# A change to a kernel

A Trainium2 kernel in Tile. Each change is traced through the code before it is run; then its result is given, and at the end why.

## The inputs

From the reference program:

~~~python
D_MODEL = 2048
BATCH = 1
SEQ = 1024
DEPTH = 1
GRID_W = 64
CTX_LEN = 256
ROWS_PER_CHUNK = 2
CHUNK = ROWS_PER_CHUNK * GRID_W
D_MIX = D_MODEL
W_A = D_MIX // 2
HEAD_DIM_A = 128
N_HEADS_A = W_A // HEAD_DIM_A
W_B = D_MIX - W_A
S5_CH = 16
S5_GROUPS = W_B // S5_CH
S5_STATE = 64
N_DIR = 2
IN_COLS = 3 * W_A + 2 * W_B
ALPHA = (2.0 * DEPTH) ** 0.25
OUT_INIT_SCALE = (8.0 * DEPTH) ** -0.25
LN_EPS = 1e-6
F32 = jnp.float32
kernel_name = "hybrid_gmlp_s5_parallel_heads_deepnorm"
_first_inputs = setup_inputs
_narrow_inputs = setup_inputs
~~~

The reference program's inputs, by name, type and shape:

~~~text
x: float32 [1, 1024, 2048]
c: float32 [1, 2048]
ctx: float32 [1, 256, 2048]
c_ctx: float32 [2048]
w_ada: float32 [1, 2048, 6144]
b_ada: float32 [1, 6144]
w_in: float32 [1, 2048, 5120]
sgu_ln_g: float32 [1, 1024]
sgu_ln_b: float32 [1, 1024]
w_spatial: float32 [1, 8, 128, 128]
b_spatial: float32 [1, 8, 128]
s5_lam_re: float32 [1, 2, 64, 64]
s5_lam_im: float32 [1, 2, 64, 64]
s5_log_step: float32 [1, 2, 64]
s5_b_re: float32 [1, 2, 64, 64, 16]
s5_b_im: float32 [1, 2, 64, 64, 16]
s5_c_re: float32 [1, 2, 64, 16, 64]
s5_c_im: float32 [1, 2, 64, 16, 64]
s5_d: float32 [1, 1024]
w_glu: float32 [1, 1024, 1024]
b_glu: float32 [1, 1024]
w_out: float32 [1, 2048, 2048]
ln_g: float32 [1, 2048]
ln_b: float32 [1, 2048]
~~~

## The kernel

This version passes the check below. Parts that the changes do not touch are left out, as marked.

~~~python
import math
from contextlib import ExitStack
import numpy as np
import concourse.bass as bass
import concourse.tile as tile
from concourse import mybir
from concourse.masks import make_identity
FT = mybir.dt.float32
FR = mybir.dt.float32r
I32 = mybir.dt.int32
AF = mybir.ActivationFunctionType
OP = mybir.AluOpType
AX = mybir.AxisListType
G = 64
GU = 2
# ... lines 16 to 18 left out
NK = KC + KL
def dap(t, offset, ap):
    return bass.AP(tensor=t.tensor, offset=t.offset + offset, ap=[list(a) for a in ap])
# ... lines 22 to 28 left out
class S5:
    def __init__(self, nc, ins, dram, ident):
        self.nc, self.ins, self.d, self.ident = nc, ins, dram, ident
# ... lines 32 to 54 left out
    def tables(self, pool, psum):
# ... lines 56 to 64 left out
        for _ in range(4):
# ... lines 66 to 86 left out
        sn, sh = s("sn"), s("sh")
        nc.scalar.activation(sn, ra, AF.Sin)
        nc.scalar.activation(sh, ra, AF.Sin, scale=0.5)
# ... lines 90 to 97 left out
        v.scalar_tensor_tensor(q, sh, 2.0, sh, op0=OP.mult, op1=OP.mult)
# ... lines 99 to 108 left out
        for lo, n_, by in ((2, 1, 1), (3, 2, 2), (5, 4, 4)):
            b = [x[:, None, by].to_broadcast([128, n_, 64]) if n_ > 1 else x[:, by:by + 1] for x in (pr, pi)]
            self.cmul(v, pr[:, lo:lo + n_], pi[:, lo:lo + n_], pr[:, 1:1 + n_], pi[:, 1:1 + n_], b[0], b[1],
# ... lines 112 to 135 left out
        def square(r, i):
            v.tensor_mul(a, r, i)
            v.scalar_tensor_tensor(b, i, -2.0, i, op0=OP.mult, op1=OP.mult)
            v.tensor_scalar(r, b, 1.0, None, op0=OP.add)
            v.tensor_scalar(i, a, 2.0, None, op0=OP.mult)
        def unit(r, i):
# ... lines 142 to 144 left out
            v.tensor_scalar(a, a, -0.5, 1.5, op0=OP.mult, op1=OP.add)
            v.tensor_mul(r, r, a)
            v.tensor_mul(i, i, a)
        for _ in range(3):
# ... lines 149 to 163 left out
        tp = tab[:, :, 0:20].rearrange("p g (r i) -> p i r g", r=2)
# ... lines 165 to 168 left out
        v.tensor_copy(tp[0:64, 0:9, 0], pr[0:64])
        v.tensor_copy(tp[64:128, 1:10, 0], pr[64:128, ::-1])
        v.tensor_scalar(tp[0:64, 0:9, 1], pi[0:64], -1.0, None, op0=OP.mult)
        v.tensor_scalar(tp[64:128, 1:10, 1], pi[64:128, ::-1], -1.0, None, op0=OP.mult)
        yield
        for h in range(2):
            gs = slice(32 * h, 32 * h + 32)
            bt = pool.tile([128, 32, 2, 16], FT, name="bt", tag="scr", bufs=2)
            nc.sync.dma_start(bt, ins["b_dp"][:, gs])
            f_ = [x[:, gs].unsqueeze(2).to_broadcast([128, 32, 16]) for x in (fr, fi)]
            w = [x.rearrange("p a g -> p (a g)")[:, 0:512].rearrange("p (g c) -> p g c", c=16) for x in (t1, t2)]
            self.cmul(v, tab[:, gs, 20:36], tab[:, gs, 36:52], f_[0], f_[1], bt[:, :, 0], bt[:, :, 1], w[0], w[1])
            for _ in range(3):
                yield
        nc.sync.dma_start(d["tab"][:, :, 0:FA], tab)
        yr, yi = (pool.tile([128, 16, 64], FT, name=x, tag="scr", bufs=2) for x in ("yr", "yi"))
        def powers(r, i, n_):
# ... lines 186 to 190 left out
            while m < n_:
# ... lines 192 to 195 left out
                bb = [x[:, None].to_broadcast([128, w_, 64]) for x in (er, ei)]
# ... lines 197 to 199 left out
                for _ in range(w_ // 2):
                    yield
        yield from powers(yr, yi, 16)
        yield
        for ri, y in enumerate((yr, yi)):
# ... lines 205 to 209 left out
        yield from powers(yr, yi, 10)
        yield
        for ri, x in enumerate((yr, yi)):
# ... lines 213 to 219 left out
        bc = [x[:, None].to_broadcast([128, 8, 64]) for x in (gr, gi)]
        self.cmul(v, qr, qi, pr[:, :8], pi[:, :8], bc[0], bc[1], t1[:, :8], t2[:, :8])
        yield "sync"
        for ri, qq in enumerate((qr, qi)):
            ps = psum([128, 4, 128])
            for k in range(4):
                nc.tensor.transpose(ps[:, k], qq[:, 2 * k:2 * k + 2].rearrange("p a g -> p (a g)"), self.ident)
            yield
            st = pool.tile([128, 4, 128], FT, name="pft", bufs=2)
            nc.scalar.activation(st, ps, AF.Copy)
            for dd in range(2):
                for a_ in range(2):
# ... lines 232 to 237 left out
                    nc.scalar.dma_start(dap(d["pf"], o, [[256, 64], [st_k, 4], [1, 64]]),
                                        st[a_ * 64:a_ * 64 + 64, :, dd * 64:dd * 64 + 64])
            yield
        yield
    def setup(self, pool, psum):
# ... lines 243 to 245 left out
        for i in range(2):
            b = pool.tile([128, GU, 2, 34], FT, name=f"bblk{i}", bufs=1)
            nc.vector.memset(b, 0.0)
            self.bb.append(b)
# ... lines 250 to 253 left out
        self.st = {}
    def t(self, shape, name, bufs=None):
        return self.pool.tile(shape, FT, name=name, bufs=bufs)
    def load(self, u):
# ... lines 258 to 260 left out
        z = self.st[u] = dict(g0=g0, n=n)
# ... lines 262 to 267 left out
        nc.sync.dma_start(z["pf"][:, :n].rearrange("p g r q -> p (g r q)"),
                          dap(d["pf"], g0 * 256, [[G * 256, 8], [0, 16], [1, n * 256]]))
        nc.sync.dma_start(z["bb"][:, :n].rearrange("p g r q -> p (g r q)"),
                          dap(ins["b_c"], g0 * 256, [[0, 8], [G * 256, 16], [1, n * 256]]))
    def load_u(self, u):
        nc, d = self.nc, self.d
        z = self.st[u]
        g0, n = z["g0"], z["n"]
        z["u"] = self.t([128, GU, NK], "uu")
        nc.sync.dma_start(z["u"][:, :n], dap(d["ub"], g0 * 128 * NK, [[NK, 128], [128 * NK, n], [1, NK]]))
    def make_t(self, u):
        z = self.st[u]
# ... lines 280 to 284 left out
        P = [z["tab"][:, :n, 10 * k:10 * k + 10].unsqueeze(3).to_broadcast([128, n, 10, 16]) for k in range(2)]
        C = [z["c"][:, :n, k][:, :, None].to_broadcast([128, n, 10, 16]) for k in range(2)]
        e.tensor_mul(tr[:, :n], P[0], C[0])
        e.tensor_mul(w[:, :n], P[1], C[1])
        e.tensor_add(tr[:, :n], tr[:, :n], w[:, :n])
        e.tensor_mul(ti[:, :n], P[1], C[0])
        e.tensor_mul(w[:, :n], P[0], C[1])
# ... lines 292 to 296 left out
    def make_e(self, u):
        z = self.st[u]
# ... lines 299 to 303 left out
        X = [z["tab"][:, :n, 53 + 26 * k:63 + 26 * k].unsqueeze(3).to_broadcast([128, n, 10, 16]) for k in range(2)]
        Y = [z["tab"][:, :n, 63 + 26 * k:79 + 26 * k][:, :, None].to_broadcast([128, n, 10, 16]) for k in range(2)]
# ... lines 306 to 311 left out
    def make_w(self, u):
        z = self.st[u]
# ... lines 314 to 326 left out
    def pe_z(self, u):
        nc = self.nc
        z = self.st[u]
        n = z["n"]
        ps = self.psum([128, 512])
        b = z["bblk"]
        for q in range(n):
            o = ps[32 * q:32 * q + 32]
            for k, T in enumerate((z["tr"], z["ti"])):
                nc.tensor.matmul(o[:, 0:160], b[:, q, k, 1:33], T[:, q].rearrange("p i c -> p (i c)"),
                                 start=(k == 0), stop=False, skip_group_check=True)
            for k, T in enumerate((z["tr"], z["ti"])):
                nc.tensor.matmul(o[:, 0:16], b[64:128, q, k, 0:32], T[64:128, q, 9],
                                 start=False, stop=(k == 1), skip_group_check=True)
        z["zps"] = ps
    def evac_z(self, u):
        nc, d = self.nc, self.d
        z = self.st[u]
# ... lines 345 to 347 left out
        ps = z["zps"]
        nc.vector.scalar_tensor_tensor(zs[:R, 0:16], self.eye[:R], self.dsk[:R, u:u + 1], ps[:R, 0:16],
                                       op0=OP.mult, op1=OP.add)
        nc.scalar.activation(zs[:R, 16:160], ps[:R, 16:160], AF.Copy)
        nc.scalar.dma_start(dap(d["z5"], g0 * 32 * 144, [[144, R], [1, 144]]), zs[:R, 0:144])
    def load_k(self, u):
        nc, d = self.nc, self.d
        z = self.st[u]
        n, g0 = z["n"], z["g0"]
        z["k"] = self.t([128, GU, 128], "uk")
        for g in range(n):
            nc.sync.dma_start(z["k"][:, g], dap(d["z5"], (g0 + g) * 32 * 144 + 32, [[16, 8], [288, 16], [1, 128]]))
    def pe_b(self, u):
        nc = self.nc
        z = self.st[u]
        n = z["n"]
        z["b"] = [self.psum([128, GU, NK]) for _ in range(2)]
# ... lines 365 to 367 left out
    def rot(self, u):
        z = self.st[u]
        n = z["n"]
        v = self.nc.vector
        P = z["p"] = [self.t([128, GU, NK], f"p{k}", 1) for k in range(4)]
        br, bi = (x[:, :n] for x in z["b"])
        er, ei = (x[:, :n].rearrange("p g a b -> p g (a b)") for x in (z["er"], z["ei"]))
        p0, p1, p2, p3 = (x[:, :n] for x in P[:4])
# ... lines 376 to 381 left out
    def scan(self, u):
        z = self.st[u]
        n = z["n"]
        v = self.nc.vector
        P = z["p"]
        for src, dst in ((P[0], P[1]), (P[2], P[3])):
            for g in range(n):
                r = z["tab"][:, g, 52:53]
                v.tensor_tensor_scan(dst[0:64, g, 1:160], r[0:64].to_broadcast([64, 159]), src[0:64, g, 0:159],
                                     0.0, op0=OP.mult, op1=OP.add)
                v.tensor_tensor_scan(dst[64:128, g, 128:160], r[64:128].to_broadcast([64, 32]),
                                     src[64:128, g, 31::-1], 0.0, op0=OP.mult, op1=OP.add)
                v.tensor_tensor_scan(dst[64:128, g, 158:31:-1], r[64:128].to_broadcast([64, 127]),
                                     src[64:128, g, 159:32:-1], dst[64:128, g, 159:160], op0=OP.mult, op1=OP.add)
    def back(self, u):
        z = self.st[u]
        n = z["n"]
        v = self.nc.vector
        P = z["p"]
        zr, zi = P[1][:, :n, 32:160], P[3][:, :n, 32:160]
# ... lines 402 to 404 left out
        p1, p3 = P[0][:, :n, 0:128], P[2][:, :n, 0:128]
        v.tensor_mul(sr[:, :n], zr, er)
        v.tensor_mul(p1, zi, ei)
        v.tensor_mul(si[:, :n], zr, ei)
# ... lines 409 to 411 left out
    def pe_y(self, u):
        nc = self.nc
        z = self.st[u]
        n = z["n"]
        y = z["y"] = self.psum([128, GU, 128])
        for g in range(n):
            nc.tensor.matmul(y[:, g], z["k"][:, g], z["u"][:, g, KC:NK], start=True, stop=False)
            for T, S in ((z["tr"], z["sr"]), (z["ti"], z["si"])):
                nc.tensor.matmul(y[:, g], T[:, g, 1:9].rearrange("p i c -> p (i c)"), S[:, g], start=False,
                                 stop=T is z["ti"])
    def evac_y(self, u):
        nc, d = self.nc, self.d
        z = self.st.pop(u)
# ... lines 425 to 427 left out
        for g in range(n):
            nc.scalar.dma_start(dap(d["y5"], (g0 + g) * 16384, [[128, 8], [1024, 16], [1, 128]]), ys[:, g])
def s5_host(i):
# ... lines 431 to 445 left out
    for q in range(GU):
        d2[32 * q + 1:32 * q + 33:2] = dk.reshape(NU, GU, 16)[:, q].T
# ... lines 448 to 450 left out
D = 2048
SEQ, CTX = 1024, 256
ALPHA = float(2.0 ** 0.25)
EPS = 1e-6
class Meter:
    def __init__(self, clock, name, engine):
        self._c, self._n, self._e = clock, name, engine
    def __getattr__(self, op):
# ... lines 459 to 461 left out
        def g(*args, **kw):
# ... lines 463 to 465 left out
            for d in out.shape[1:]:
                n *= d
            c = self._c
            if self._n == "pe":
                src = args[2] if len(args) > 2 and op == "matmul" else args[1]
                rate = 0.42 if src.dtype == FR else (1.7 if op == "matmul" else 0.85)
                c.pe += max(n, 64) * rate * (0.5 if out.shape[0] < 64 else 1.0)
            elif self._n == "dve":
                c.dve = max(c.dve, c.pe) + (n + 90) / 0.96
            elif self._n == "pool":
# ... lines 476 to 479 left out
        return g
class Clock:
    pe = dve = pool = act = 0.0
class Metered:
    def __init__(self, nc):
        self.clock = c = Clock()
        self._nc = nc
        self.vector, self.scalar = Meter(c, "dve", nc.vector), Meter(c, "act", nc.scalar)
        self.tensor, self.gpsimd, self.sync = Meter(c, "pe", nc.tensor), Meter(c, "pool", nc.gpsimd), nc.sync
    def __getattr__(self, n):
        return getattr(self._nc, n)
class Weights:
    def __init__(self, nc, pool, chunks):
        self.nc, self.pool, self.chunks = nc, pool, chunks
        self.raw, self.hl = {}, {}
        self.nl = self.ns = 0
        self.pool2 = pool
    def load_to(self, i):
        while self.nl <= min(i, len(self.chunks) - 1):
            t = self.raw[self.nl] = self.pool.tile([128, 1024], FT, name="wraw")
            self.nc.sync.dma_start(t, self.chunks[self.nl])
            self.nl += 1
    def split_to(self, i):
        self.load_to(i)
        while self.ns <= min(i, len(self.chunks) - 1):
            t = self.raw.pop(self.ns)
            hi = self.pool2.tile([128, 1024], FR, name="whi", bufs=2)
            lo = self.pool2.tile([128, 1024], FR, name="wlo", bufs=2)
            self.nc.scalar.activation(hi, t, AF.Copy)
            self.nc.vector.tensor_sub(lo, t, hi.bitcast(FT))
            self.hl[self.ns] = (hi, lo)
            self.ns += 1
    def get(self, i):
        self.split_to(i)
        return self.hl.pop(i)
def build(tc, a, out, scratch):
    nc = Metered(tc.nc)
    ck = nc.clock
    V, S, T, P, SP = nc.vector, nc.scalar, nc.tensor, nc.gpsimd, nc.sync
    es = ExitStack()
    consts = es.enter_context(tc.tile_pool(name="consts", bufs=1))
    slots = es.enter_context(tc.tile_pool(name="slots", bufs=16))
    wpool = es.enter_context(tc.tile_pool(name="wpool", bufs=2))
    pp_es = ExitStack()
    pp = pp_es.enter_context(tc.tile_pool(name="pp", bufs=1, space=bass.MemoryType.PSUM))
# ... lines 525 to 532 stand in the diff
    col0 = {"u": 0, "v": 8, "za": 16, "ub": 24, "zb": 32}
    def add(key, src):
        first[key] = len(chunks)
        chunks.append(src)
    for b in blocks[:2]:
        add((b, 0), a["w_in"][col0[b[0]] + b[1], 0])
    for b in blocks[:2]:
        add((b, 1), a["w_in"][col0[b[0]] + b[1], 1])
    for b in blocks[2:]:
        for c in range(2):
# ... lines 543 to 551 stand in the diff
        r = W.get(i)
        W.load_to(i + 2 - held)
        if not held:
            W.split_to(i + 1)
        return r
    tasks = []
    def pump(n=1):
        for _ in range(n):
            for t in list(tasks):
                if next(t, StopIteration) is StopIteration:
                    tasks.remove(t)
    def wait(n):
        for _ in range(n):
            yield
    def until(t):
        while ck.pe < t:
            yield
    def room(ahead=2500):
        while ck.dve > ck.pe + ahead:
            yield
    def start(t):
        if next(t, StopIteration) is not StopIteration:
            tasks.insert(0, t)
    def drain(*ts):
# ... lines 576 to 584 stand in the diff
    SP.dma_start(bada, a["b_mod"])
    vecs = consts.tile([128, 3, 8], FT, name="vecs")
    SP.dma_start(vecs, a["vecs"])
    cc = consts.tile([128, 2, 16], FT, name="cc")
    SP.dma_start(cc, a["cc"])
    sc = consts.tile([128, 2, 16], FT, name="sc")
# ... lines 591 to 604 stand in the diff
        rsqrt(lnw[:, n0:n1, 1], lnw[:, n0:n1, 2], lnw[:, n0:n1, 3])
    pro = ExitStack()
    pro_p = pro.enter_context(tc.tile_pool(name="pro", bufs=1))
    cs = pro_p.tile([128, 16, 32], FT, name="cs")
# ... lines 609 to 618 stand in the diff
        if j < 32:
            ada[j] = pro_p.tile([128, 4, 512], FT, name="ada", bufs=3)
            SP.dma_start(ada[j], a["w_mod"][j // 4, j % 4])
    for j in range(3):
# ... lines 623 to 634 stand in the diff
        if i == 0:
            mvb[s] = bank("sy", 1)
        t = ada.pop(4 * s + i)
        for q in range(4):
            T.matmul(mvb[s][32 * q:32 * q + 32], cs[:, 4 * i + q], t[:, q], start=(i == 0), stop=(i == 3),
                     skip_group_check=True)
        ada_load(4 * s + i + 3)
        if i == 3:
            mvs = mvb[s, 1] = pro_p.tile([128, 512], FT, name="mvs")
            S.activation(mvs, mvb[s], AF.Copy)
    def mods(s):
        mvs = mvb[s, 1]
        pt = bank("ps", 1)
        for b in range(4):
            T.transpose(pt[:, b * 128:b * 128 + 128], mvs[:, b * 128:b * 128 + 128], ident)
        red = ss[:, s]
# ... lines 651 to 678 stand in the diff
        e = bank("ps", 1) if extra else None
        n = 0
        for c in order:
            hi, lo = wget((key, c))
# ... lines 683 to 691 stand in the diff
        return o, e
    vb = [[bank("mm", 4) for _ in range(2)] for _ in range(2)]
    wt0 = {}
    def pro_main(k, b):
        c, kk = divmod(k, 8)
        if kk == 0:
# ... lines 698 to 704 stand in the diff
    W.split_to(1)
    W.pool2 = wpool
    for i in range(4):
        matvec(0, i)
    tp = turn(0)
    for k in range(16):
        s = k // 2
        if k % 2 == 0:
            mods(s)
        if k:
            pro_main(k - 1, 0)
        modulate(k, tp)
        if k:
            pro_main(k - 1, 1)
        if k % 2 == 0 and s < 7:
            norm(s + 1)
        if s < 7:
            for i in range(2):
                matvec(s + 1, 2 * (k % 2) + i)
        if k < 15:
            tp = turn(k + 1)
        if k == 1:
            W.load_to(3)
        if k == 6:
            W.split_to(3)
            W.load_to(5)
    for b in range(2):
        pro_main(15, b)
    pro.close()
    st_es = ExitStack()
    st_p = st_es.enter_context(tc.tile_pool(name="st", bufs=1))
    def v_out(m, o):
        vg = st_p.tile([128, 1024], FT, name="vg", tag="sta")
        for h in range(2):
            S.activation(vg[:, halves[h]], o[h], AF.Gelu)
        vt = st_p.tile([128, 8, 128], FT, name="vt", tag="stb")
        yield from wait(2)
        for h in range(2):
            pt = bank("ps", 1)
            for i in range(4):
                T.transpose(pt[:, i * 128:i * 128 + 128], vg[:, (4 * h + i) * 128:(4 * h + i) * 128 + 128], ident)
            yield
            S.activation(vt[:, 4 * h:4 * h + 4].rearrange("p a b -> p (a b)"), pt, AF.Copy)
            for i in range(4):
                V.bn_stats(stats[:, 4 * h + i, m], vt[:, 4 * h + i])
            yield from wait(2)
        S.dma_start(scratch["v"][m], vt)
    def v_first():
        for b in range(2):
            yield from v_out(b, vb[b])
    vf = v_first()
    next(vf)
    tasks.append(vf)
    cx_es = ExitStack()
    cT_p = cx_es.enter_context(tc.tile_pool(name="cT", bufs=1))
    cT = cT_p.tile([128, 16, 2, 256], FR, name="cT")
    cxT = {k: (cT[:, k, 0], cT[:, k, 1]) for k in range(16)}
    cl_es = ExitStack()
    cl_p = cl_es.enter_context(tc.tile_pool(name="cl", bufs=1))
    cstat = consts.tile([128, 4, 6], FT, name="cstat")
    cw = consts.tile([128, 4], FT, name="cw")
    def ctx_task():
        for t in range(2):
            cl = cl_p.tile([128, 2048], FT, name="cl")
            SP.dma_start(cl, a["ctx"][t * 128:t * 128 + 128])
            yield from wait(3)
            for s in range(4):
                V.bn_stats(cstat[:, s], cl[:, s * 512:s * 512 + 512])
            V.bn_aggr(cw[:, 0:2], cstat)
            rsqrt(cw[:, 1:2], cw[:, 2:3], cw[:, 3:4])
            yield
            V.tensor_scalar(cl, cl, cw[:, 0:1], cw[:, 2:3], op0=OP.subtract, op1=OP.mult)
            yield from wait(4)
            for k0 in range(0, 16, 4):
                tp = bank("sb", 2)
                for q in range(4):
                    k = k0 + q
                    T.transpose(tp[:, q * 128:q * 128 + 128], cl[:, k * 128:k * 128 + 128], ident)
                yield
                for q in range(4):
                    k = k0 + q
                    sh, sl = ss[:, k // 2, k % 2, 1:2], ss[:, k // 2, 2 + k % 2, 1:2]
                    x = tp[:, q * 128:q * 128 + 128]
                    hi, lo = (c[:, t * 128:t * 128 + 128] for c in cxT[k])
                    S.activation(hi, x, AF.Identity, bias=sh, scale=sl)
                    xm = cl_p.tile([128, 128], FT, name="xm", bufs=2)
                    V.tensor_scalar(xm, x, sl, sh, op0=OP.mult, op1=OP.add)
                    V.tensor_sub(lo, xm, hi.bitcast(FT))
# ... lines 793 to 795 left out
    tasks.append(ct)
    for m in (2, 3):
        o, _ = block(("v", m))
        start(v_out(m, o))
    drain(ct)
    cl_es.close()
    us_es = ExitStack()
    us_p = us_es.enter_context(tc.tile_pool(name="us", bufs=2))
    def bias_task():
        for h in range(8):
            ws = us_p.tile([128, 128], FT, name="ws")
            SP.dma_start(ws, a["w_sp"][h])
            bs = us_p.tile([128, 128], FT, name="bs", bufs=1)
            SP.dma_start(bs, dap(a["b_sp"], h * 128, [[0, 128], [1, 128]]))
            yield from wait(4)
            rs = bank("sy", 1)
            T.matmul(rs[:, :128], ones, ws, start=True, stop=True)
            yield from wait(2)
            V.scalar_tensor_tensor(bs, rs[:, :128], vecs[:, 1, h:h + 1], bs, op0=OP.mult, op1=OP.add)
            S.dma_start(scratch["bp"][h], bs)
    def ub_evac(m, o, e):
        us = us_p.tile([128, 8, NK], FT, name="us")
        S.activation(us[:, :, 0:KC].rearrange("p j k -> p k j"), e[:, :256].rearrange("p (k j) -> p k j", j=8), AF.Copy)
        for h in range(2):
            S.activation(us[:, :, KC + 64 * h:KC + 64 * h + 64].rearrange("p j k -> p k j"),
                         o[h].rearrange("p (k j) -> p k j", j=8), AF.Copy)
        for j in range(8):
            S.dma_start(dap(scratch["ub"], (8 * m * 128 + 16 * (7 - j)) * NK, [[128 * NK, 8], [NK, 16], [1, NK]]), us[:, j])
    tasks.append(bias_task())
    for m in range(8):
        o, e = block(("ub", m), extra=cxT)
        ub_evac(m, o, e)
    drain()
    us_es.close()
    cx_es.close()
    s5 = S5(nc, a, scratch, ident)
    def s5_task():
        with tc.tile_pool(name="tab", bufs=1) as tp:
            for t in s5.tables(tp, lambda sh: bank("sb", 2).rearrange("p (a b) -> p a b", a=sh[1])):
                if t == "sync":
                    yield from until(ck.dve + 500)
                else:
                    yield from room(1500)
        sp = s5_es.enter_context(tc.tile_pool(name="s5", bufs=2))
        def psum(shape):
            t = bank("sb", 2) if len(shape) == 3 and shape[2] == NK else bank("sy", 1)
            if len(shape) == 2:
                return t
            n = shape[1] * shape[2]
            return t[:, :n].rearrange("p (a b) -> p a b", a=shape[1])
        s5.setup(sp, psum)
        ready.append(1)
        s5.load(0)
        s5.load_u(0)
        yield from until(ck.pe + 6000)
        s5.make_t(0)
        tt = ck.pool + 1000
# ... lines 853 to 856 left out
        yield from until(tt)
        s5.pe_z(0)
        yield from until(ck.pe + 1500)
        s5.evac_z(0)
        yield from until(ck.act + 1500)
        s5.load_k(0)
        tk = ck.act + 4000
        for u in range(NU + 1):
            more = u + 1 < NU
            if u < NU:
                yield from until(tw)
# ... lines 868 to 873 left out
                yield from room()
                s5.rot(u)
            if u:
                yield from until(max(tb, tk0))
                s5.pe_y(u - 1)
                yield from until(ck.pe + 500)
# ... lines 880 to 883 left out
            yield from room()
            if more:
                s5.make_t(u + 1)
                tt = ck.pool
            s5.scan(u)
            yield from room()
            s5.back(u)
            tb = ck.dve
            if more:
                s5.make_e(u + 1)
                yield from room()
                yield from until(tl)
                s5.make_w(u + 1)
                tw = ck.dve
                yield from until(tt)
                s5.pe_z(u + 1)
                yield from until(ck.pe + 500)
                s5.evac_z(u + 1)
                yield from until(ck.act + 500)
# ... lines 903 to 905 left out
    s5_es = ExitStack()
    s5t = s5_task()
    tasks.append(s5t)
    for m in range(4, 8):
        o, _ = block(("v", m))
        start(v_out(m, o))
    while not ready or len(tasks) > 1:
        ck.pe += 1300
        pump()
    s2_es = ExitStack()
    s2 = s2_es.enter_context(tc.tile_pool(name="s2", bufs=1))
    ln_finish(0, 8)
    hv = {}
    def head_in(h):
        vh = s2.tile([128, 8, 128], FT, name="vh")
        SP.dma_start(vh, scratch["v"][h])
        ws = s2.tile([128, 128], FT, name="wsp")
        SP.dma_start(ws, a["w_sp"][h])
        bp = s2.tile([128, 128], FT, name="bp")
        SP.dma_start(bp, scratch["bp"][h])
        hv[h] = vh, ws, bp
        yield from wait(4)
        for n in range(0, 8, 4):
            for i in range(n, n + 4):
                V.tensor_scalar(vh[:, i], vh[:, i], lnw[:, i, 0:1], lnw[:, i, 2:3], op0=OP.subtract, op1=OP.mult)
            yield
    def head_out(h, ug, zs):
        vh, ws, bp = hv.pop(h)
        yield from wait(2)
        for c in range(2):
            mx = bank("ps", 1)
            for n in range(4):
                T.matmul(mx[:, n * 128:n * 128 + 128], vh[:, 4 * c + n], ws, start=True, stop=True)
            yield
            tm = s2.tile([128, 4, 128], FT, name="tm")
            V.scalar_tensor_tensor(tm, mx.rearrange("p (a b) -> p a b", a=4), vecs[:, 0, h:h + 1],
                                   bp[:, None, :].to_broadcast([128, 4, 128]), op0=OP.mult, op1=OP.add)
            tf = tm.rearrange("p a b -> p (a b)")
            V.tensor_mul(tf, tf, ug[:, halves[c]])
            yield
            V.tensor_mul(ug[:, halves[c]], tf, zs[:, halves[c]])
            yield from wait(3)
        SP.dma_start(scratch["ya"][h], ug)
        if h < 7:
            yield from head_in(h + 1)
    start(head_in(0))
    for h in range(8):
        o, _ = block(("u", h))
        ug = st_p.tile([128, 1024], FT, name="ug", tag="sta")
        for c in range(2):
            S.activation(ug[:, halves[c]], o[c], AF.Gelu)
        o, _ = block(("za", h))
        zs = st_p.tile([128, 1024], FT, name="zs", tag="stb")
        for c in range(2):
            S.activation(zs[:, halves[c]], o[c], AF.Silu)
        ho = head_out(h, ug, zs)
        start(ho)
    def gate_task(gp):
        for c in range(2):
            cols = slice(1024 * c, 1024 * c + 1024)
            acc = gp.tile([128, 1024], FT, name="acc")
            w = {}
            for i in range(18):
                if i < 16:
                    w[i] = gp.tile([128, 1024], FT, name="gw", bufs=3)
                    SP.dma_start(w[i], a["w_gate"][i * 128:i * 128 + 128, cols])
                yield
                if i == 2:
                    V.tensor_scalar(acc, w[0], sc[:, 0, 0:1], None, op0=OP.mult)
                elif i > 2:
                    V.scalar_tensor_tensor(acc, w[i - 2], sc[:, 0, i - 2:i - 1], acc, op0=OP.mult, op1=OP.add)
            br = gp.tile([128, 1024], FT, name="gw", bufs=3)
            SP.dma_start(br[0:1], a["b_gate"][None, cols])
            yield from wait(8)
            for h in halves:
                ps = bank("ps", 1)
                T.matmul(ps, ones, acc[:, h], start=True, stop=True)
                yield
# ... lines 984 to 990 stand in the diff
            yr[k] = p.tile([128, 8, 128], FT, name="yr", tag=("yr", "gw")[k % 2], bufs=3)
            SP.dma_start(yr[k], scratch["y5"][128 * k:128 * k + 128].rearrange("p (j k) -> p j k", j=8))
        for k in range(6):
            load(k)
# ... lines 995 to 1006 stand in the diff
    g1_es = ExitStack()
    g1 = gt = None
    for m in range(8):
        if m == 7:
            drain(s5t)
        if g1 is None and s5t not in tasks:
            s5_es.close()
            g1 = g1_es.enter_context(tc.tile_pool(name="g1", bufs=1))
            gt = gate_task(g1)
            tasks.append(gt)
        if m == 7:
            drain(gt)
            tasks.append(y5_task(g1))
        o, _ = block(("zb", m))
        if m == 0:
            drain(ho)
            s2_es.close()
        zs = st_p.tile([128, 1024], FT, name="szb", tag="stb")
        for c in range(2):
            S.activation(zs[:, halves[c]], o[c], AF.Silu)
        S.dma_start(scratch["sz"][m], zs)
    drain()
    g1_es.close()
    st_es.close()
    pp_es.close()
    pp_es = ExitStack()
# ... lines 1033 to 1041 stand in the diff
        sz = gp.tile([128, 1024], FT, name="sz", bufs=1)
# ... lines 1043 to 1160 stand in the diff
    C = np.ascontiguousarray
    o = s5_host(i)
    o["x"], o["ctx"] = C(i["x"][0]), C(i["ctx"][0])
    o["cc"] = C(np.stack([i["c"][0].reshape(16, 128).T, i["c_ctx"].reshape(16, 128).T], axis=1))
    w = i["w_ada"][0]
    w2 = w[:, :4096].reshape(4, 4, 128, 2, 8, 256)
    o["w_mod"] = C(w2.transpose(4, 0, 2, 1, 3, 5).reshape(8, 4, 128, 4, 512))
    o["w_gate"] = C(w[:, 4096:])
    b = i["b_ada"][0]
    o["b_mod"] = C(b[:4096].reshape(2, 8, 2, 128).transpose(3, 1, 0, 2).reshape(128, 8, 4))
    o["b_gate"] = C(b[4096:])
    o["vecs"] = C(np.stack([i[n][0].reshape(8, 128).T for n in ("sgu_ln_g", "sgu_ln_b", "b_glu")], axis=1))
    o["w_in"] = C(i["w_in"][0].reshape(2, 8, 128, 40, 128).transpose(3, 0, 2, 1, 4).reshape(40, 2, 128, 1024))
    o["w_glu"] = C(i["w_glu"][0].reshape(8, 128, 8, 128).transpose(2, 1, 0, 3).reshape(8, 128, 1024))
    wo = np.roll(i["w_out"][0].reshape(4, 4, 128, 8, 256), -2, axis=0)
    o["w_out"] = C(wo.transpose(3, 0, 2, 1, 4).reshape(8, 4, 128, 1024))
    o["w_sp"] = C(i["w_spatial"][0].transpose(0, 2, 1))
    o["b_sp"] = C(i["b_spatial"][0])
# ... lines 1179 to 1185 stand in the diff
def kernel(**inputs):
    import concourse.bacc as bacc
    from concourse.bass_utils import run_bass_kernel_spmd
    laid = host({k: np.asarray(v) for k, v in inputs.items()})
    nc = bacc.Bacc("TRN2", target_bir_lowering=False, num_devices=1)
    arrays, aps = {}, {}
    for name, arr in laid.items():
        arrays[f"in_{name}_dram"] = arr
        aps[name] = nc.dram_tensor(f"in_{name}_dram", arr.shape, mybir.dt.from_np(arr.dtype), kind="ExternalInput").ap()
    out = nc.dram_tensor("out_0_dram", (1, SEQ, D), FT, kind="ExternalOutput").ap()
    with tile.TileContext(nc) as tc:
        program(nc, tc, aps, out[0])
    r = run_bass_kernel_spmd(nc, [arrays], core_ids=[0])
    return r.results[0]["out_0_dram"]
~~~

## The check

Each version is built for the chip and then run in the instruction-level simulator with its race detector on. The run must end, and the outputs must be finite and agree with the reference within bounds. A version can fail by a data race, a semaphore race, a deadlock, NaN or inf, wrong values, a read of memory that it has not written, or a refusal by the build. The simulator fills memory that was never written with NaN and refuses most reads of bytes that still belong to an earlier tile. Tile gives a tile its slot at its first write; tiles of one tag take their slots in the order in which the code first writes them, while other ready work may be reordered; a deadlock over slots is found when the kernel is built.

## Change 1, to the kernel above

~~~diff
--- before.py
+++ after.py
@@ -525,8 +525,11 @@
     es.enter_context(tc.manual_schedule())
     def bank(tag, bufs):
         return pp.tile([128, 512], FT, name=tag, tag=tag, bufs=bufs)
-    def slot(dt, name):
-        return slots.tile([128, 2048], dt, name=name, tag="slot", bufs=16)
+    def slot(dt, name, h):
+        return slots.tile([128, 1024], dt, name=name, tag=f"slot{h}", bufs=16)
+    def parts(name, h):
+        t = slot(FR, name, h)
+        return t[:, 0:512], t[:, 512:1024]
     chunks, first = [], {}
     blocks = ([("v", m) for m in range(4)] + [("ub", m) for m in range(8)] + [("v", m) for m in range(4, 8)]
               + [(n, h) for h in range(8) for n in ("u", "za")] + [("zb", m) for m in range(8)])
@@ -543,9 +546,10 @@
             add((b, c), a["w_in"][col0[b[0]] + b[1], c])
     for m in range(8):
         add(("glu", m), a["w_glu"][m])
-    for n in range(8):
-        for c in range(4):
-            add(("out", n, c), a["w_out"][n, c])
+    for h in range(2):
+        for n in range(8):
+            for c in range(4):
+                add(("out", h, n, c), a["w_out"][n, c])
     W = Weights(nc, wpool, chunks)
     def wget(key, held=0):
         i = first[key]
@@ -576,9 +580,9 @@
         while any(t in tasks for t in ts) if ts else tasks:
             ck.pe += 1300
             pump()
-    ident = consts.tile([128, 128], FT, name="ident")
+    io = consts.tile([128, 256], FT, name="io")
+    ident, ones = io[:, 0:128], io[:, 128:256]
     make_identity(tc.nc, ident)
-    ones = consts.tile([128, 128], FT, name="ones")
     V.memset(ones, 1.0)
     ss = consts.tile([128, 8, 4, 2], FT, name="ss")
     bada = consts.tile([128, 8, 4], FT, name="bada")
@@ -591,14 +595,23 @@
     S.activation(sc, cc, AF.Silu)
     stats = consts.tile([128, 8, 8, 6], FT, name="stats")
     lnw = consts.tile([128, 8, 6], FT, name="lnw")
-    def rsqrt(var, r, t):
+    def sqrt(var, t):
         V.tensor_scalar(var, var, EPS, None, op0=OP.add)
         S.activation(t, var, AF.Sqrt)
+    def newton(var, r, t):
         V.reciprocal(r, t)
+        yield
         V.tensor_mul(t, r, r)
+        yield
         V.tensor_mul(t, t, var)
+        yield
         V.tensor_scalar(t, t, -0.5, 1.5, op0=OP.mult, op1=OP.add)
+        yield
         V.tensor_mul(r, r, t)
+    def rsqrt(var, r, t):
+        sqrt(var, t)
+        for _ in newton(var, r, t):
+            pass
     def ln_finish(n0, n1, groups=8):
         for n in range(n0, n1):
             V.bn_aggr(lnw[:, n, 0:2], stats[:, n, :groups])
@@ -609,10 +622,10 @@
     V.memset(cs, 0.0)
     for m in range(2):
         V.tensor_copy(cs[:, :, m], sc[:, m])
-    xn = [slot(FT, "xn").rearrange("p (t c) -> p t c", t=8) for _ in range(8)]
+    xn = [[slot(FT, "xn", h).rearrange("p (t c) -> p t c", t=4) for h in range(2)] for _ in range(8)]
     for t in range(0, 8, 2):
         for s in range(8):
-            SP.dma_start(xn[s][:, t:t + 2],
+            SP.dma_start(xn[s][t // 4][:, t % 4:t % 4 + 2],
                          dap(a["x"], t * 128 * D + s * 256, [[D, 128], [128 * D, 2], [1, 256]]))
     ada = {}
     def ada_load(j):
@@ -623,12 +636,12 @@
         ada_load(j)
     def norm(s):
         for t in range(8):
-            V.tensor_scalar(xn[s][:, t], xn[s][:, t], lnw[:, t, 0:1], lnw[:, t, 2:3],
+            V.tensor_scalar(xn[s][t // 4][:, t % 4], xn[s][t // 4][:, t % 4], lnw[:, t, 0:1], lnw[:, t, 2:3],
                             op0=OP.subtract, op1=OP.mult)
     for t in range(0, 8, 2):
         for tt in (t, t + 1):
             for s in range(8):
-                V.bn_stats(stats[:, tt, s], xn[s][:, tt])
+                V.bn_stats(stats[:, tt, s], xn[s][tt // 4][:, tt % 4])
         ln_finish(t, t + 2)
     mvb = {}
     def matvec(s, i):
@@ -651,28 +664,26 @@
         V.tensor_reduce(red, pt.rearrange("p (b q m) -> p b m q", b=4, q=4)[:, :, 0:2], axis=AX.X, op=OP.add)
         V.tensor_add(red, red, bada[:, s].unsqueeze(2).to_broadcast([128, 4, 2]))
         V.tensor_scalar(ss[:, s, 2:4], ss[:, s, 2:4], 1.0, None, op0=OP.add)
-    xT = {}
+    xT = [{}, {}]
     halves = [slice(0, 512), slice(512, 1024)]
     def turn(k):
         tp = [bank("sb", 2) for _ in range(2)]
         for t in range(8):
             T.transpose(tp[t // 4][:, (t % 4) * 128:(t % 4) * 128 + 128],
-                        xn[k // 2][:, t, (k % 2) * 128:(k % 2) * 128 + 128], ident)
+                        xn[k // 2][t // 4][:, t % 4, (k % 2) * 128:(k % 2) * 128 + 128], ident)
         return tp
     def modulate(k, tp):
-        x = slot(FR, "xT")
-        hi, lo = xT[k] = (x[:, 0:1024], x[:, 1024:2048])
         sh, sl = ss[:, k // 2, k % 2, 0:1], ss[:, k // 2, 2 + k % 2, 0:1]
         for h in range(2):
-            o = halves[h]
-            S.activation(hi[:, o], tp[h], AF.Identity, bias=sh, scale=sl)
+            hi, lo = xT[h][k] = parts("xT", h)
+            S.activation(hi, tp[h], AF.Identity, bias=sh, scale=sl)
             xm = pro_p.tile([128, 512], FT, name="xm", bufs=2)
             V.tensor_scalar(xm, tp[h], sl, sh, op0=OP.mult, op1=OP.add)
-            V.tensor_sub(lo[:, o], xm, hi[:, o].bitcast(FT))
-    def kstep(banks, wt, x, st, en):
+            V.tensor_sub(lo, xm, hi.bitcast(FT))
+    def kstep(banks, wt, k, st, en):
         for p_, (i, j) in enumerate(((0, 0), (0, 1), (1, 0))):
-            for o, cols, xx in banks:
-                T.matmul(o, wt[i], xx(x)[j][:, cols], start=st and p_ == 0, stop=en and p_ == 2,
+            for o, x in banks:
+                T.matmul(o, wt[i], x[k][j], start=st and p_ == 0, stop=en and p_ == 2,
                          skip_group_check=True)
     def block(key, order=(0, 1), extra=None):
         o = [bank("mm", 4) for _ in range(2)]
@@ -683,9 +694,9 @@
             for kk in range(8):
                 k = 8 * c + kk
                 wt = (hi[:, kk * 128:kk * 128 + 128], lo[:, kk * 128:kk * 128 + 128])
-                bs = [(o[h], halves[h], lambda k_: xT[k_]) for h in range(2)]
+                bs = list(zip(o, xT))
                 if extra:
-                    bs.append((e[:, :256], slice(0, 256), lambda k_: extra[k_]))
+                    bs.append((e[:, :256], extra))
                 kstep(bs, wt, k, n == 0, n == 15)
                 n += 1
                 pump()
@@ -698,7 +709,7 @@
             wt0[b] = W.get(first[("v", b), c])
         hi, lo = wt0[b]
         wt = (hi[:, kk * 128:kk * 128 + 128], lo[:, kk * 128:kk * 128 + 128])
-        kstep([(vb[b][h], halves[h], lambda k_: xT[k_]) for h in range(2)], wt, k, k == 0, k == 15)
+        kstep(list(zip(vb[b], xT)), wt, k, k == 0, k == 15)
     W.load_to(1)
     norm(0)
     W.pool2 = pro_p
@@ -984,7 +995,7 @@
                 V.tensor_add(br[0:1, h], ps[0:1], br[0:1, h])
                 yield
             SP.dma_start(scratch["gate"][None, cols], br[0:1])
-    y5 = {}
+    y5 = [{}, {}]
     def y5_task(p):
         yr = {}
         def load(k):
@@ -995,12 +1006,12 @@
             yield
         yield
         for k in range(8):
-            t = slot(FR, "y5")
-            y5[k] = (t[:, 0:1024], t[:, 1024:2048])
             nat = yr[k].rearrange("p j k -> p k j")
-            hi, lo = (x.rearrange("p (k j) -> p k j", j=8) for x in y5[k])
-            S.activation(hi, nat, AF.Copy)
-            V.tensor_sub(lo, nat, hi.bitcast(FT))
+            for h in range(2):
+                y5[h][k] = parts("y5", h)
+                hi, lo = (x.rearrange("p (k j) -> p k j", j=8) for x in y5[h][k])
+                S.activation(hi, nat[:, 64 * h:64 * h + 64], AF.Copy)
+                V.tensor_sub(lo, nat[:, 64 * h:64 * h + 64], hi.bitcast(FT))
             if k + 6 < 8:
                 load(k + 6)
             yield
@@ -1033,9 +1044,12 @@
     pp2 = pp_es.enter_context(tc.tile_pool(name="pp2", bufs=8, space=bass.MemoryType.PSUM))
     def bank2():
         return pp2.tile([128, 512], FT, name="mo")
+    z0_es = ExitStack()
+    z0_p = z0_es.enter_context(tc.tile_pool(name="z0", bufs=2))
+    z0 = z0_p.tile([128, 4, 2048], FT, name="z0", bufs=1)
     g_es = ExitStack()
     gp = g_es.enter_context(tc.tile_pool(name="gp", bufs=2))
-    yT = {}
+    yT = [{}, {}]
     for m in range(8):
         o = [bank2() for _ in range(2)]
         hi, lo = wget(("glu", m))
@@ -1043,118 +1057,142 @@
         SP.dma_start(sz, scratch["sz"][m])
         for k in range(8):
             wt = (hi[:, k * 128:k * 128 + 128], lo[:, k * 128:k * 128 + 128])
-            kstep([(o[h], halves[h], lambda k_: y5[k_]) for h in range(2)], wt, k, k == 0, k == 7)
-            pump()
-        t = slot(FR, "yb")
-        yT[8 + m] = (t[:, 0:1024], t[:, 1024:2048])
+            kstep(list(zip(o, y5)), wt, k, k == 0, k == 7)
         for h in range(2):
-            hh = halves[h]
             sg = gp.tile([128, 512], FT, name="sg")
             S.activation(sg, o[h], AF.Sigmoid, bias=vecs[:, 2, m:m + 1])
-            V.tensor_mul(sg, sg, sz[:, hh])
+            V.tensor_mul(sg, sg, sz[:, halves[h]])
             y = gp.tile([128, 512], FT, name="yy")
-            V.tensor_add(y, y5[m][0][:, hh].bitcast(FT), y5[m][1][:, hh].bitcast(FT))
+            V.tensor_add(y, y5[h][m][0].bitcast(FT), y5[h][m][1].bitcast(FT))
             V.tensor_mul(y, y, sg)
-            S.activation(yT[8 + m][0][:, hh], y, AF.Copy)
-            V.tensor_sub(yT[8 + m][1][:, hh], y, yT[8 + m][0][:, hh].bitcast(FT))
-    yar = []
-    for h in range(8):
-        if h < 3:
-            yar.append(gp.tile([128, 1024], FT, name="yar", tag="yr", bufs=3))
-            SP.dma_start(yar[h], scratch["ya"][h])
-    def ya_split():
-        for h in range(8):
-            t = slot(FR, "ya")
-            yT[h] = (t[:, 0:1024], t[:, 1024:2048])
-            S.activation(yT[h][0], yar[h], AF.Copy)
-            V.tensor_sub(yT[h][1], yar[h], yT[h][0].bitcast(FT))
-            if h + 3 < 8:
-                yar.append(gp.tile([128, 1024], FT, name="yar", tag="yr", bufs=3))
-                SP.dma_start(yar[h + 3], scratch["ya"][h + 3])
-            yield
-    tasks.append(ya_split())
+            hi_, lo_ = yT[h][8 + m] = parts("yb", h)
+            S.activation(hi_, y, AF.Copy)
+            V.tensor_sub(lo_, y, hi_.bitcast(FT))
+        if m % 2:
+            SP.dma_start(z0[:, m // 2], a["x"][m // 2 * 128:m // 2 * 128 + 128])
+    g_es.close()
+    def ya_task(p):
+        for i in range(16):
+            h, m = divmod(i, 8)
+            for j in range(i, i + 5 if i == 0 else min(i + 5, 16)):
+                if j not in yar:
+                    yar[j] = p.tile([128, 512], FT, name="yar", bufs=5)
+                    SP.dma_start(yar[j], scratch["ya"][j % 8][:, halves[j // 8]])
+            if i == 0:
+                yield
+            hi, lo = yT[h][m] = parts("ya", h)
+            S.activation(hi, yar[i], AF.Copy)
+            V.tensor_sub(lo, yar[i], hi.bitcast(FT))
+            yield
+    yar = {}
     def out_mm(oo, k, kk, wt, t, st, en):
+        y = yT[t // 4][k]
         for p_, (i, j) in enumerate(((0, 0), (0, 1), (1, 0))):
-            T.matmul(oo, yT[k][i][:, t * 128:t * 128 + 128], wt[j][:, kk * 256:kk * 256 + 256],
+            T.matmul(oo, y[i][:, t % 4 * 128:t % 4 * 128 + 128], wt[j][:, kk * 256:kk * 256 + 256],
                      start=st and p_ == 0, stop=en and p_ == 2, skip_group_check=True)
-    def residual(p, n, t, nt, ps, xr, gt):
-        z = p.tile([128, 2, 256], FT, name="z")[:, :nt]
-        V.tensor_mul(z, ps, gt[:, None, :].to_broadcast([128, nt, 256]))
-        V.scalar_tensor_tensor(z, xr, ALPHA, z, op0=OP.mult, op1=OP.add)
+    def residual(n, t, z, ps, gt):
+        nt = z.shape[1]
+        V.tensor_mul(ps, ps, gt[:, None, :].to_broadcast([128, nt, 256]))
+        V.scalar_tensor_tensor(z, z, ALPHA, ps, op0=OP.mult, op1=OP.add)
         for i in range(nt):
             V.bn_stats(stats[:, t + i, n], z[:, i])
-        return z
-    def out_block(p, n):
-        o = [bank2() for _ in range(4)]
-        gt = p.tile([128, 256], FT, name="gt", bufs=1)
+    def gate(n):
+        gt = z0_p.tile([128, 256], FT, name="gt")
         SP.dma_start(gt, dap(scratch["gate"], 256 * n, [[0, 128], [1, 256]]))
+        return gt
+    def out_block(h, n, z):
+        o = [bank2() for _ in range(2)]
+        gt = gate(n)
         for c in range(4):
-            wt = wget(("out", n, c))
-            if (n, c) == (6, 3):
-                W.pool2 = p
-                W.split_to(first["out", 7, 2])
-                W.pool2 = wpool
-            for kk in range(4):
-                k = (8 + 4 * c + kk) % 16
-                for t in range(8):
-                    out_mm(o[t // 2][:, (t % 2) * 256:(t % 2) * 256 + 256], k, kk, wt, t,
+            wt = wget(("out", h, n, c))
+            for i in range(4):
+                for j in range(4):
+                    kk, t = (i, j) if c < 3 else (2 * (i % 2) + j % 2, 2 * (i // 2) + j // 2)
+                    out_mm(o[t // 2][:, (t % 2) * 256:(t % 2) * 256 + 256], (8 + 4 * c + kk) % 16, kk, wt, 4 * h + t,
                            c == 0 and kk == 0 and t % 2 == 0, c == 3 and kk == 3)
                 pump()
-        if n == 6:
-            W.split_to(first["out", 7, 3])
-        for t in range(0, 8, 2):
-            xr = p.tile([128, 2, 256], FT, name="xr")
-            SP.dma_start(xr, dap(a["x"], t * 128 * D + 256 * n, [[D, 128], [128 * D, 2], [1, 256]]))
-            z = residual(p, n, t, 2, o[t // 2].rearrange("p (a b) -> p a b", a=2), xr, gt)
-            P.dma_start(dap(scratch["z"], t * 128 * D + 256 * n, [[D, 128], [128 * D, 2], [1, 256]]), z)
-    out_block(gp, 0)
-    drain()
-    g_es.close()
+                if c == 3 and i % 2:
+                    ps = o[i // 2].rearrange("p (a b) -> p a b", a=2)
+                    z(n, i - 1, ps, gt)
+    yp_es = ExitStack()
+    yp = yp_es.enter_context(tc.tile_pool(name="yp", bufs=1))
+    yt = ya_task(yp)
+    start(yt)
+    for n in range(8):
+        out_block(0, n, lambda n, t, ps, gt: residual(n, t, z0[:, t:t + 2, 256 * n:256 * n + 256], ps, gt))
+        if n == 3:
+            drain(yt)
+            yp_es.close()
     f_es = ExitStack()
-    fp = f_es.enter_context(tc.tile_pool(name="fp", bufs=2))
-    lng = fp.tile([128, 2048], FT, name="lng", bufs=1)
+    fp = f_es.enter_context(tc.tile_pool(name="fp", bufs=1))
+    lng = fp.tile([128, 2048], FT, name="lng")
     SP.dma_start(lng, dap(a["ln_g"], 0, [[0, 128], [1, 2048]]))
-    lnb = fp.tile([128, 2048], FT, name="lnb", bufs=1)
+    lnb = fp.tile([128, 2048], FT, name="lnb")
     SP.dma_start(lnb, dap(a["ln_b"], 0, [[0, 128], [1, 2048]]))
-    for n in range(1, 7):
-        out_block(fp, n)
-    wts = [W.get(first["out", 7, c]) for c in range(4)]
-    gt = fp.tile([128, 256], FT, name="gt", bufs=1)
-    SP.dma_start(gt, dap(scratch["gate"], 256 * 7, [[0, 128], [1, 256]]))
-    H = 896
-    def rows(t):
-        xr = fp.tile([128, 2, 256], FT, name="xr")
-        SP.dma_start(xr[:, 0], a["x"][t * 128:t * 128 + 128, 1792:2048])
-        r = [xr]
+    z1 = []
+    for t in range(4):
+        z1.append([slot(FT, "z1", 0) for _ in range(2)])
         for i in range(2):
-            zr = fp.tile([128, H], FT, name="zr", bufs=3) if i else wpool.tile([128, 1024], FT, name="wraw")[:, :H]
-            SP.dma_start(zr, dap(scratch["z"], t * 128 * D + H * i, [[D, 128], [1, H]]))
-            r.append((zr, slice(H * i, H * i + H)))
-        return r
-    def finish(z, cols, t, pool_add):
+            SP.dma_start(z1[t][i], a["x"][512 + t * 128:640 + t * 128, 1024 * i:1024 * i + 1024])
+    def finish(t, z, cols, on_pool):
         m, r = lnw[:, t, 0:1], lnw[:, t, 2:3]
         V.scalar_tensor_tensor(z, z, m, lng[:, cols], op0=OP.subtract, op1=OP.mult)
-        if pool_add:
+        if on_pool:
             S.activation(z, z, AF.Identity, bias=0.0, scale=r)
             P.tensor_add(z, z, lnb[:, cols])
         else:
             V.scalar_tensor_tensor(z, z, r, lnb[:, cols], op0=OP.mult, op1=OP.add)
-        S.dma_start(out[t * 128:t * 128 + 128, cols], z)
-    nxt = rows(0)
-    for t in range(8):
-        xr, *zr = nxt
-        if t < 7:
-            nxt = rows(t + 1)
+    def ln_task():
+        ln_finish(0, 4)
+        yield
+        for t in range(4):
+            for i in range(2):
+                c = slice(1024 * i, 1024 * i + 1024)
+                finish(t, z0[:, t, c], c, True)
+                yield from wait(4)
+            SP.dma_start(out[t * 128:t * 128 + 128], z0[:, t])
+    def z1_sum(n, t, ps, gt):
+        for i in range(2):
+            z = z1[t + i][n // 4][:, n % 4 * 256:n % 4 * 256 + 256]
+            residual(n, 4 + t + i, z[:, None], ps[:, i:i + 1], gt)
+    lt = ln_task()
+    tasks.append(lt)
+    for n in range(7):
+        out_block(1, n, z1_sum)
+    drain()
+    gt = gate(7)
+    wts = [W.get(first["out", 1, 7, c]) for c in range(4)]
+    H = [slice(0, 1024), slice(1024, 2048)]
+    def var(t):
+        return lnw[:, t, 1:2], lnw[:, t, 2:3], lnw[:, t, 3:4]
+    def last(t, z, between=()):
+        between = iter(between)
+        for i in range(2):
+            finish(t, z[i], H[i], True)
+            next(between, None)
+            SP.dma_start(out[t * 128:t * 128 + 128, H[i]], z[i])
+        for _ in between:
+            pass
+    for t in range(4, 8):
         o = bank2()[:, 0:256]
         for c in range(4):
             for kk in range(4):
                 out_mm(o, (8 + 4 * c + kk) % 16, kk, wts[c], t, c == 0 and kk == 0, c == 3 and kk == 3)
-        z = residual(fp, 7, t, 1, o.rearrange("p (a b) -> p a b", a=1), xr[:, 0:1], gt)
-        ln_finish(t, t + 1)
-        finish(zr[0][0], zr[0][1], t, True)
-        finish(zr[1][0], zr[1][1], t, False)
-        finish(z[:, 0], slice(1792, 2048), t, False)
+        if t == 7:
+            last(6, z1[2])
+        residual(7, t, z1[t - 4][1][:, None, 768:1024], o.rearrange("p (a b) -> p a b", a=1), gt)
+        V.bn_aggr(lnw[:, t, 0:2], stats[:, t])
+        sqrt(*var(t)[::2])
+        if 4 < t < 7:
+            last(t - 1, z1[t - 5], newton(*var(t)))
+        else:
+            list(newton(*var(t)))
+    for i, x, y, p in ((1, 256, 1024, 1), (0, 0, 1024, 0), (1, 0, 256, 0)):
+        c = slice(1024 * i + x, 1024 * i + y)
+        finish(7, z1[3][i][:, x:y], c, p)
+        SP.dma_start(out[896:1024, c], z1[3][i][:, x:y])
     f_es.close()
+    z0_es.close()
     pp_es.close()
     es.close()
 def host(i):
@@ -1179,7 +1217,7 @@
     o["ln_g"], o["ln_b"] = C(i["ln_g"][0]), C(i["ln_b"][0])
     return o
 SCRATCH = dict(gate=(2048,), bp=(8, 128, 128), pf=(8, G, 2, 128), tab=(128, G, F), z5=(G, 16, 2, 144), ub=(G, 128, NK), y5=(1024, 1024),
-               v=(8, 128, 8, 128), ya=(8, 128, 1024), sz=(8, 128, 1024), z=(1024, 2048))
+               v=(8, 128, 8, 128), ya=(8, 128, 1024), sz=(8, 128, 1024))
 def program(nc, tc, aps, out):
     scratch = {n: nc.dram_tensor(f"tmp_{n}", list(s), FT, kind="Internal").ap() for n, s in SCRATCH.items()}
     build(tc, aps, out, scratch)
~~~

### Trace

1. The hunks in order.
- `slot`: tags `slot0` and `slot1`, each 16 × [128,1024]. `parts` cuts one tile into two 512-column views.
- Chunks: `("out", h, n, c)`, 64 of them.
- `io` [128,256] holds `ident` and `ones`.
- `rsqrt` is split into `sqrt` and the generator `newton`.
- `xn`, `xT`, `modulate`, `kstep`, `block`, `pro_main`: indexed by half.
- `y5` is indexed by half, written in `y5_task`.
- Pool `z0`: `z0` [128,4,2048] and `gt` with 2 bufs. `gp` shrinks.
- The ya loads move to pool `yp` (5 × 2 KiB). `out_block` takes a half and uses two PSUM banks.
- The switch `W.pool2 = p` near `(6, 3)` is removed. Scratch `z` is removed.
- Tail: `z1` in `slot0`, `ln_task`, `wts` for `("out", 1, 7, c)`, a loop over t = 4..7 with `last`, then `finish`.

2. Slots in the prologue. `slot0` gets 8 xn tiles (allocations 0..7), then xT 8..23. xT[8+j] at `modulate(8+j)` needs an xn slot back. xn[j] is last read by `turn(2j+1)`, emitted at k = 2j. For j = 0 that precedes k = 8; for j = 7, `turn(15)` is emitted at k = 14, before `modulate(15)`. The DMA destination is `t % 4:t % 4 + 2` with even t, so it is 0:2 or 2:4, within four. `slot1` has the same count. This closes.

3. `kstep` operands. `zip(o, xT)` gives (bank, dict), and `x[k][j]` is a [128,512] view for a 512-column bank. The extra pair is `e[:, :256]` with cxT values of [128,256]. Both fit one bank. `pro_main(k-1)` runs after `modulate(k-1)`, so each entry exists.

4. `rsqrt`. `for _ in newton(...)` exhausts the generator, so the operations and their order match the old five. `sqrt(*var(t)[::2])` passes columns 1 and 3 of `lnw`, which are var and t. `ones` is written by `V.memset(ones, 1.0)` and `ident` by `make_identity`, on disjoint columns.

5. y5. `nat` is [128,128,8]; `nat[:, 64h:64h+64]` is [128,64,8] and `hi` is 512 = 64·8. The task is appended before `block(("zb", 7))` and yields before its first write. It pumps once per k step, so y5[h][k] follows the last read of xT[h][k]. The y5 tiles take the xT[0..7] slots, yb takes xT[8..15] and ya takes y5[0..7] after the glu loop. Allocations are then 24..31, 32..39 and 40..47 in each tag. This closes.

6. Space in the final phase, in bytes per partition: slots 2·16·4096 = 131072; wpool with wraw, whi, wlo at 2·4096 each = 24576; z0 32768 + gt 2048 = 34816; fp 16384. The consts are io 1024, ss 256, bada 128, vecs 96, cc 128, sc 128, stats 1536, lnw 192, cstat 96, and cw rounded up to 32, making 3616. The total is 210464. The Trainium skill's SBUF page gives about 208 KiB usable. It fits with about 2,400 to spare. With `gp` (12 KiB) or `yp` (10 KiB) in place of `fp` the sum is smaller.

7. `out_block` for half 0. At c = 0, even t with kk = 0 sets `start`; odd t relies on cleared bits in the same bank and overwrites, as the PSUM page of the Trainium skill describes. At c = 3, i = 0 gives (kk,t) = (0,0),(1,0),(0,1),(1,1), and i = 1 gives kk = 2,3 for t = 0,1. After i = 1, bank 0 is complete and `z(n, 0, ...)` reads it. After i = 3, bank 1 is complete with t = 2. Every (kk,t) is met once.

8. Are the ya tiles ready? c = 0 and c = 1 read k = 8..15 and pump eight times. `start(yt)` stops at the first yield, so pumps 1..8 write yT[0][0..7]. c = 2 begins at k = 0. Half 1 is written during n = 1 and the rest is drained at n = 3. yar[5] reuses the slot of yar[0], already read. This closes.

9. `residual` writes PSUM from VectorE in fp32 with one PSUM input; the second instruction has z in SBUF and ps in PSUM. Both are legal. `z1` allocations 48..55 in `slot0` take the slots of yb half 0, last read in `out_block(0, 7)`, emitted before. z0 columns are all updated before `ln_finish(0, 4)`. This closes.

10. Weight tiles in steady state. After `wget` of i−1, chunk i is split and i+1 is raw. `wget(i)` loads i+2 (two wraw live) and splits i+1. whi then holds i and i+1; the slot of i−1 is free because its matmuls were emitted earlier. Two slots are enough here.

11. Weight tiles at the tail. Let i0 be the index of `("out", 1, 7, 0)`, so the last four chunks are i0..i0+3. The last `wget` is for i0−1 in `out_block(1, 6)`; it leaves i0 split and i0+1 raw. Then `wts = [W.get(first["out", 1, 7, c]) for c in range(4)]` runs with no matmul between the gets.
- c = 0: i0 is already split, and holds one whi and one wlo slot.
- c = 1: i0+1 takes the slot of i0−1. Both slots are now held.
- c = 2: `split_to(i0+2)` calls `self.pool2.tile([128, 1024], FR, name="whi", bufs=2)`, and `self.nc.scalar.activation(hi, t, AF.Copy)` is its first write.

Is there another pool at this point? The last assignment before it is `W.pool2 = wpool` in the prologue. The deleted lines `W.pool2 = p`, `W.split_to(first["out", 7, 2])` had supplied two further slots in the old version. The whole tail stands in the diff and nothing replaces them.

12. Can the slot of i0 come free some other way? Its readers are the `out_mm(..., wts[c], t, ...)` calls, in order t = 4: c 0,1,2,3; t = 5: c 0,1,2,3; up to t = 7. wts[0] is read last at t = 7. The t = 4 matmuls with wts[2] precede that on TensorE and need the activation of i0+2. That activation needs the release of i0 or i0+1, which comes only after t = 7. The cycle is: ScalarE write of the third whi → slot release → matmul t = 7 c = 0 → earlier matmul t = 4 c = 2 → the same ScalarE write. The code enters `tc.manual_schedule()`, whose name indicates code order on each engine. Only hoisting the c = 0 and c = 1 matmuls of all four t ahead of t = 4's c = 2 would break it. wlo has the same cycle.

13. The remaining tail: `last(4..6)` and the three pieces of t = 7 (1280:2048, 0:1024, 1024:1280) cover all columns. Nothing else is found.

14. Weighing: space, slot rotation of the halves, PSUM flags and the ya timing all close. The one fault is four weight pairs held in two-slot tags, independent of data. Forecast: the build finds a deadlock over the `whi` slots at the third `W.get` of the tail.

Verdict before the run: it deadlocks (chance of passing: 4 in 100).

### Result

The version deadlocked.

~~~text
DeadlockException: Deadlock detected!
Tile whi_14743 (needed by I-14745, InstActivation from kernel.py::463) is waiting for a slot of tag 'whi' (without tag= or offset=, a tile's tag is its name) of pool 'wpool' (bufs=2); all of that tag's slots are held by whi_14671, whi_14737.
If the tiles on a line above must be live at the same time, raise bufs= for their tag or give some of them another tag.
  line 1234, in kernel: with tile.TileContext(nc) as tc:
~~~

## Trying a fix

Step 11 found this. `whi_14743` is the third `W.get` of the tail, its first write the `activation(hi, t, AF.Copy)` in `split_to`; holders `whi_14671` and `whi_14737` are chunks i0 and i0+1. Two further pairs need slots, and `slot0` has eight idle.

~~~diff
--- before.py
+++ after.py
@@ -495,4 +495,5 @@
         self.nl = self.ns = 0
         self.pool2 = pool
+        self.kw = dict(bufs=2)
     def load_to(self, i):
         while self.nl <= min(i, len(self.chunks) - 1):
@@ -504,6 +505,6 @@
         while self.ns <= min(i, len(self.chunks) - 1):
             t = self.raw.pop(self.ns)
-            hi = self.pool2.tile([128, 1024], FR, name="whi", bufs=2)
-            lo = self.pool2.tile([128, 1024], FR, name="wlo", bufs=2)
+            hi = self.pool2.tile([128, 1024], FR, name="whi", **self.kw)
+            lo = self.pool2.tile([128, 1024], FR, name="wlo", **self.kw)
             self.nc.scalar.activation(hi, t, AF.Copy)
             self.nc.vector.tensor_sub(lo, t, hi.bitcast(FT))
@@ -1162,5 +1163,7 @@
     drain()
     gt = gate(7)
-    wts = [W.get(first["out", 1, 7, c]) for c in range(4)]
+    wts = [W.get(first["out", 1, 7, c]) for c in range(2)]
+    W.pool2, W.kw = slots, dict(tag="slot0", bufs=16)
+    wts += [W.get(first["out", 1, 7, c]) for c in range(2, 4)]
     H = [slice(0, 1024), slice(1024, 2048)]
     def var(t):
~~~

The last two pairs become allocations 56 to 59 of `slot0`. They take slots of ya half 0, last read in `out_block(0, 7)`, so eight z1 tiles and four weight tiles occupy 12 of 16 slots. No space is added to the 210464 bytes. Each `wraw` slot is released by a split emitted earlier, so two remain enough. The remaining risk is a fault in the rewritten tail or elsewhere that the deadlock hid, since nothing has yet been simulated. Chance of passing: 85 in 100.

The patched version passed the check.

The run confirms that the deadlock is gone and that no second fault showed in the simulator; the patched version was not run on a chip. The patch cures the fault by giving the last two pairs real slots that stood idle. It keeps the whole change and adds no wait beyond the slots' own, giving up only four idle `slot0` slots.

## Why change 1 failed

Tiles that must be live at the same time need that many slots. The rule comes from the message's own advice: raise `bufs=` for the tag, or give some of the tiles another tag. Before the change the list `wts` was protected by `W.pool2 = p` with its early `W.split_to(first["out", 7, 2])`, which placed the second and third of the four pairs in a second pool.

On a chip. The build stops while the instructions are being ordered, so no program exists and nothing reaches a chip.

The trace in hindsight. The forecast before the first run was right, by the right cause: step 11 decided it, and step 12 closed the cycle. Step 8 is false where it says "Half 1 is written during n = 1". `out_block(0, 0)` pumps 4 times for each of 4 chunks, 16 times in all. Pumps 9 to 16 therefore write half 1 while n = 0 is in c = 2 and 3, and `drain(yt)` at n = 3 finds nothing left to write. The step's conclusion stands. Step 12 rested partly on a guess, the meaning of `tc.manual_schedule()` taken from its name. The message settles the doubt there about hoisted matmuls: no such order saved the build. Its sentence that begins "Only hoisting" also asks for too much: the c = 0 matmuls of all four t ahead of t = 4's c = 2 would free the slot of i0 for the third pair, and those of c = 1 would have to precede only t = 4's c = 3. The space total of step 6 is untouched by the patched version, whose extra pairs lie in slots already counted.

To carry over. Where code keeps several of a helper's tiles live together, count them and compare that with `bufs` of their tag in the pool now in force. Do so again when a change removes a temporary switch of the pool that the helper allocates from.
